# A change to a kernel

A Trainium2 kernel in raw Bass. Each change is traced through the code before it is run; then its result is given, and at the end why.

## The inputs

From the reference program:

~~~python
D_MODEL = 1024
BATCH = 1
SEQ = 256
DEPTH = 2
GRID_W = 64
CTX_LEN = 256
N_MIXERS = 2
N_ATTN_LAYERS = (DEPTH + 1) // 2
N_LRU_LAYERS = DEPTH // 2
HEAD_DIM = 64
N_HEADS = 16
N_KV_HEADS = 4
GROUP = N_HEADS // N_KV_HEADS
WINDOW = 128
ATTN_BLOCK = 128
ROPE_THETA = 10000.0
D_RNN = 1280
LRU_BLOCKS = 16
LRU_BLOCK_W = D_RNN // LRU_BLOCKS
CONV_W = 4
CONV_LEFT = 2
LRU_C = 8.0
N_EXPERTS = 64
TOP_K = 8
N_GROUPS = 8
TOPK_GROUPS = 4
D_EXPERT = 256
ROUTED_SCALE = 2.5
MOE_BLOCK = 128
RMS_EPS = 1e-6
kernel_name = 'hybrid_swa_sink_rglru_moe_dit'
~~~

The reference program's inputs, by name, type and shape:

~~~text
x: float32 [1, 256, 1024]
c: float32 [1, 1024]
ctx: float32 [1, 256, 1024]
c_ctx: float32 [1024]
ada_w: float32 [2, 1024, 6144]
ada_b: float32 [2, 6144]
norm1_g: float32 [2, 1024]
norm2_g: float32 [2, 1024]
attn_w_qkv: float32 [1, 1024, 1536]
attn_w_o: float32 [1, 1024, 1024]
attn_sink: float32 [1, 16]
lru_w_in: float32 [1, 1024, 2560]
lru_conv_w: float32 [1, 4, 1280]
lru_conv_b: float32 [1, 1280]
lru_wa: float32 [1, 2, 16, 80, 80]
lru_ba: float32 [1, 2, 1280]
lru_wx: float32 [1, 2, 16, 80, 80]
lru_bx: float32 [1, 2, 1280]
lru_lam: float32 [1, 2, 1280]
lru_w_out: float32 [1, 1280, 1024]
moe_router_w: float32 [2, 1024, 64]
moe_router_bias: float32 [2, 64]
moe_w_gate: float32 [2, 64, 1024, 256]
moe_w_up: float32 [2, 64, 1024, 256]
moe_w_down: float32 [2, 64, 256, 1024]
shared_w_gate: float32 [2, 1024, 256]
shared_w_up: float32 [2, 1024, 256]
shared_w_down: float32 [2, 256, 1024]
final_g: float32 [1024]
~~~

## The kernel

This version passes the check below. Parts that the changes do not touch are left out, as marked.

~~~python
import math
import concourse.bass as bass
from concourse import mybir
from contextlib import ExitStack
F32 = mybir.dt.float32
BF16 = mybir.dt.bfloat16
F32R = mybir.dt.float32r
I32 = mybir.dt.int32
U32 = mybir.dt.uint32
ALU = mybir.AluOpType
ACT = mybir.ActivationFunctionType
AX = mybir.AxisListType
P = 128
D = 1024
KD = D // P
SEQ = 256
CTX = 256
TOK = SEQ + CTX
LAT_TILES = SEQ // P
TILES = TOK // P
NMOD = 6
SH1, SC1, GATE1, SH2, SC2, GATE2 = range(NMOD)
EPS = 1e-6
GRID_W = 64
ROPE_THETA = 10000.0
HEADS = 16
KV = 4
GROUP = HEADS // KV
HD = 64
QD = HEADS * HD
# ... lines 31 to 33 left out
SCALE = HD ** -0.5
NEG = -1e30
RNN = 1280
# ... lines 37 to 42 left out
TOPK = 8
GROUPS = 8
PER_GROUP = EXPERTS // GROUPS
# ... lines 46 to 59 left out
FIELD = {}
# ... lines 61 to 65 left out
class Chain:
    def __init__(self, eng, sem):
        self.eng, self.sem, self.n = eng, sem, 0
# ... lines 69 to 74 left out
class Core:
    def __init__(self, nc, stack, ins, table, out):
        self.nc, self.stack, self.ins, self.out = nc, stack, ins, out
        self.table_dram = table
        self.mod_rows = nc.dram_tensor("mod_rows", (2, 2, NMOD * D), F32, kind="Internal").ap()
        self.h2_rows = nc.dram_tensor("h2_rows", (TOK, D), F32, kind="Internal").ap()
        self.y_rows = nc.dram_tensor("y_rows", (TOK * TOPK, D), F32, kind="Internal").ap()
        self.mod_layer = 0
        self.sems = []
    def sem(self, name):
        self.sems.append(self.nc.alloc_semaphore(name=name))
        return self.sems[-1]
# ... lines 87 to 92 left out
    def mod_slots(self, first, n):
        return self.mods[:, first:first + n, :] if first < 8 else self.mods_rest[:, first - 8:first - 8 + n, :]
    def mod(self, t, m):
        return self.mod_slots(MOD_SLOT[self.mod_layer][t // LAT_TILES][m], 1)[:, 0, :]
    def mod_source(self, layer, stream, a, b):
        rows = self.mod_rows[layer, stream, a * D:b * D]
        return rows.partition_broadcast(P).rearrange("p (m d) -> p m d", d=D)
# ... lines 100 to 186 stand in the diff
                dve.wait_ge(x_in, 48)
# ... lines 188 to 211 stand in the diff
        self.squared, self.rooted = g.sem(tag + "_squared"), g.sem(tag + "_rooted")
        self.steps, self.ready = g.sem(tag + "_steps"), g.sem(tag + "_ready")
    def act(self, act, t):
# ... lines 215 to 217 left out
        act.activation(g.root[:, t:t + 1], g.sumsq[:, t:t + 1], ACT.Sqrt, bias=g.eps[:, 0:1], scale=1.0 / D).then_inc(self.rooted, 1)
    def dve(self, dve, t):
        g, h = self.g, self.g.h[:, t, :]
        dve.wait_ge(self.rooted, t + 1)
        dve.reciprocal(g.rstd[:, t:t + 1], g.root[:, t:t + 1]).then_inc(self.steps, 1)
        dve.wait_ge(self.steps, 2 * t + 1 if self.shift else t + 1)
        rows = dve.scalar_tensor_tensor(h, g.x[:, t, :], g.rstd[:, t:t + 1], self.gain(t), ALU.mult, ALU.mult)
        if self.shift is None:
            rows.then_inc(self.ready, 1)
            return
        rows.then_inc(self.steps, 1)
        dve.wait_ge(self.steps, 2 * t + 2)
        dve.tensor_tensor(h, h, self.shift(t), ALU.add).then_inc(self.ready, 1)
def qkv_phase(g, qT, kT, v):
    nc, ins = g.nc, g.ins
    PAIRS = HEADS // 2
    CH = 256
    NCH = QKV // CH
    HALF_Q = QD // 2
    with ExitStack() as st:
        sb = lambda n, s, d=F32: st.enter_context(nc.sbuf_tensor(n, s, d))
        h_hi = sb("n1_h_hi", [P, KD, TOK], F32R)
        h_lo = sb("n1_h_lo", [P, KD, TOK], F32R)
        w_hi = sb("qkv_w_hi", [P, 2, KD, CH], F32R)
        w_lo = sb("qkv_w_lo", [P, 2, KD, CH], F32R)
# ... lines 243 to 248 stand in the diff
        w_first = [g.sem(f"qkv_w_first{m}") for m in range(WPARTS)]
        hturned, h_high, h_split, hi_s, lo_s = (g.sem("qkv_" + n) for n in ("hturned", "h_high", "h_split", "hi_s", "lo_s"))
# ... lines 251 to 254 left out
        BANKS = 3
        on_dve = lambda n: jobs[n][1] < LAT_TILES and jobs[n][0] < NCH - 1
# ... lines 257 to 262 stand in the diff
        with nc.Block() as block:
            @block.sync
            def _(sp):
                src = ins["attn_w_qkv"][0].rearrange("(p k) n -> p k n", k=KD)
                for n, (c, k0, k1) in enumerate(parts):
# ... lines 268 to 270 left out
                    if c < NCH - 2:
                        half, a = divmod(c, 2)
                        for s in range(2):
                            c0 = half * HALF_Q + s * (HALF_Q // 2) + a * (CH // 2)
                            sp.dma_start(w[:, c % 2, k0:k1, s * (CH // 2):(s + 1) * (CH // 2)],
                                         src[:, k0:k1, c0:c0 + CH // 2]).then_inc(done, 16)
                    else:
                        sp.dma_start(w[:, c % 2, k0:k1, :], src[:, k0:k1, c * CH:(c + 1) * CH]).then_inc(done, 16)
            def chunk_loaded(c):
                return 16 * sum((2 if b < NCH - 2 else 1) for b in range(1, c + 1) if b % 2 == c % 2)
            def turned_out(copy, m, done):
                kind, i = chunks[m]
                ps = g.ps[:, 6 + m % 2, :]
                if kind == "q":
                    copy(qT[:, i, :], ps).then_inc(done, 1)
                else:
                    copy(kT[0:HD, i, 0, :], ps[0:HD, :]).then_inc(done, 1)
# ... lines 288 to 323 left out
            def _(dve):
                chain = Chain(dve, chain_s)
                def rows_low(t):
                    for b in range(2):
                        dve.wait_ge(h_high, 2 * t + b + 1)
                        part = (slice(None), slice(4 * b, 4 * b + 4), slice(t * P, (t + 1) * P))
# ... lines 330 to 345 left out
                halves = lambda a: a.rearrange("p (h x s f) -> p h x s f", x=2, s=2, f=HD // 4)
                for n, (c, t) in enumerate(jobs):
# ... lines 348 to 352 left out
                    c0, s0 = (FIELD[f][0] + t * HD for f in ("rope_c", "rope_s"))
# ... lines 354 to 356 left out
                    chain.done(dve.tensor_tensor(heads(out), heads(ps), cos, ALU.mult))
                    for s in range(2):
                        last = chain.done(dve.tensor_tensor(halves(rot)[:, :, :, s, :], halves(ps)[:, :, :, 1 - s, :],
                                                            sin[:, None, :, s, :].to_broadcast([P, nh, 2, HD // 4]), ALU.mult))
# ... lines 361 to 366 stand in the diff
                    turned_out(dve.tensor_copy, m, turned_v)
# ... lines 368 to 373 stand in the diff
                    if t:
                        pe.wait_ge(h_split, 2 * t)
                    for k in range(KD):
                        last = pe.transpose(g.ps[:, k // 4, (k % 4) * P:(k % 4 + 1) * P], g.h[:, t, k::KD], g.ident)
                    last.then_inc(hturned, 1)
                turn_rows(0)
                for n, (c, t) in enumerate(jobs):
# ... lines 381 to 385 left out
                    for k in range(KD):
# ... lines 387 to 390 left out
                        tok = slice(t * P, (t + 1) * P)
                        for m, (h, wp) in enumerate(((h_hi, w_hi), (h_lo, w_hi), (h_hi, w_lo))):
                            cols = wp[:, c % 2, k, :]
                            if c < NCH - 2:
                                cols = cols.rearrange("p (s g d) -> p g s d", s=2, d=HD)
# ... lines 396 to 401 stand in the diff
                    if m >= 2:
                        pe.wait_ge(turned_a if m % 2 else turned_v, m // 2)
                    for t in range(TILES):
                        src = qk[:, t, (QD if kind == "k" else 0) + i * P:(QD if kind == "k" else 0) + (i + 1) * P]
                        last = pe.transpose(g.ps[:, 6 + m % 2, t * P:(t + 1) * P], src, g.ident)
                    last.then_inc(turned, 1)
def attention_phase(g, qT, kT, v, o):
    nc, ins = g.nc, g.ins
# ... lines 410 to 414 left out
    with ExitStack() as st:
        sb = lambda n, s, d=F32: st.enter_context(nc.sbuf_tensor(n, s, d))
# ... lines 417 to 427 left out
        HALF = HEADS // 2
        with nc.Block() as block:
            @block.sync
            def _(sp):
                sp.dma_start(sink[:], ins["attn_sink"][0].partition_broadcast(P)).then_inc(sink_in, 16)
# ... lines 433 to 479 left out
                def finish(n):
                    t, hs = n // 2, slice(n % 2 * HALF, (n % 2 + 1) * HALF)
                    dve.wait_ge(biased, HALF * (n + 1))
                    dve.tensor_tensor(sinkexp[:, t, hs], nbias[:, t, hs], sink[:, hs], ALU.add).then_inc(sink_arg, 1)
                    dve.wait_ge(sink_exp, n + 1)
                    dve.wait_ge(exped, HALF * (n + 1))
                    chain.link(dve.tensor_tensor(rowsum[:, t, hs], rowsum[:, t, hs], sinkexp[:, t, hs], ALU.add))
                    chain.link(dve.reciprocal(rowsum[:, t, hs], rowsum[:, t, hs]))
                    dve.wait_ge(mixed, HALF * (n + 1))
                    dve.tensor_tensor(o[:, t, n % 2 * 512:(n % 2 + 1) * 512].rearrange("p (h d) -> p h d", d=HD),
                                      g.ps[:, O_BANK + n % 2, :].rearrange("p (h d) -> p h d", d=HD),
                                      rowsum[:, t, hs, None].to_broadcast([P, HALF, HD]), ALU.mult).then_inc(o_evac, 1)
# ... lines 492 to 511 left out
            def _(act):
# ... lines 513 to 522 left out
                for u in range(len(units) + AHEAD):
                    if u < len(units):
# ... lines 525 to 530 left out
                        act.activation(prob[:, u % S_BANKS, k0:TOK], g.ps[:, u % S_BANKS, k0:TOK], ACT.Exp,
                                       bias=nbias[:, t, hd:hd + 1], scale=SCALE, accum_out=rowsum[:, t, hd:hd + 1]).then_inc(exped, 1)
                    if u >= LAG and (u - LAG) % 2 == 1 and u - LAG < len(units):
                        copy(u - LAG)
# ... lines 535 to 541 stand in the diff
        sb = lambda n, s, d=F32: st.enter_context(nc.sbuf_tensor(n, s, d))
# ... lines 543 to 549 stand in the diff
        w_ready = [g.sem(f"{tag}_w_ready{i}") for i in range(nk // WG)]
        turned, done, h_stored = g.sem(tag + "_turned"), g.sem(tag + "_done"), g.sem(tag + "_h_stored")
        hturned, hT_done = g.sem(tag + "_hturned"), g.sem(tag + "_hT_done")
        g.h_stored, g.h_stores = h_stored, tiles
        norm = NormRows(g, tag + "_n2", lambda t: g.mod(t, SH2), lambda t: g.mod(t, SC2))
# ... lines 555 to 568 stand in the diff
                    if rows > kp:
                        sp.wait_ge(padded[i % 2], i // 2 + 1)
                    sp.dma_start(w[0:kp, WG * i:WG * (i + 1), :], w_dram[:, WG * i:WG * (i + 1), :]).then_inc(w_ready[i], 16)
                for t in range(tiles):
                    sp.wait_ge(norm.ready, t + 1)
                    sp.dma_start(g.h2_rows[t * P:(t + 1) * P, :], g.h[:, t, :]).then_inc(h_stored, 16)
            @block.tensor
            def _(pe):
                def turn_rows(t):
                    pe.wait_ge(norm.ready, t + 1)
# ... lines 579 to 582 left out
                    last.then_inc(hturned, 1)
# ... lines 584 to 591 left out
                for t in range(tiles):
# ... lines 593 to 597 left out
                    for k in range(nk):
                        if t == 0 and k % WG == 0:
                            pe.wait_ge(w_ready[k // WG], 16)
                        for j in range(2):
# ... lines 602 to 607 stand in the diff
                turn_rows(tiles - 1)
            @block.scalar
            def _(act):
                for dst, stream, r0, r1 in late_mods:
                    act.dma_start(g.mod_slots(dst, r1 - r0), g.mod_source(g.mod_layer, stream, r0, r1)).then_inc(mod_in, 16)
                if src is not None:
# ... lines 614 to 617 left out
                def rows_turned(t):
                    act.wait_ge(hturned, t + 1)
# ... lines 620 to 622 left out
                for t in range(tiles):
                    act.wait_ge(added, t + 1)
# ... lines 625 to 630 left out
            def _(dve):
                if src is not None:
                    for t in range(tiles):
                        dve.wait_ge(turned, t + 1)
                        dve.tensor_copy(srcT[:, KD // 2:KD, t * P:(t + 1) * P],
                                        g.ps[:, 1, :].rearrange("p (k c) -> p k c", c=P)).then_inc(turned_v, 1)
                if rows > kp:
# ... lines 638 to 643 stand in the diff
                    dve.wait_ge(done, t + 1)
                    if t >= 2:
                        dve.wait_ge(added, t - 1)
                    y = g.ps[:, 4 + 2 * (t % 2):6 + 2 * (t % 2), :].rearrange("p a b -> p (a b)")
                    dve.tensor_tensor(gated[:, t % 2, :], y, g.mod(t, GATE1), ALU.mult).then_inc(gated_s, 1)
# ... lines 649 to 654 stand in the diff
        self.slot = sb(n + "slot", [P, tiles, EXPERTS])
        self.entry = sb(n + "entry", [P, tiles, EXPERTS, 3])
        self.expert = sb(n + "expert", [1, NBMAX], I32)
        self.count = sb(n + "count", [1, 1], I32)
class ExpertWeights:
    def __init__(self, g, sb, layer):
        ins, tag = g.ins, f"m{layer}_"
        self.wgu = sb(tag + "wgu", [P, 2, 2, KD, FE])
        self.wd = sb(tag + "wd", [P, 2, KF, D])
        self.wgu_in = [g.sem(f"{tag}wgu_in{q}") for q in range(2)]
        self.wd_in = [g.sem(f"{tag}wd_in{q}") for q in range(2)]
        self.gate_up_w = [ins[n][layer].rearrange("e (p k) f -> e p k f", k=KD) for n in ("moe_w_gate", "moe_w_up")]
        self.down_w = ins["moe_w_down"][layer].rearrange("e (p j) d -> e p j d", j=KF)
# ... lines 668 to 676 left out
class PairWeights:
    def __init__(self, g, sb, layer):
        ins, tag = g.ins, f"m{layer}_"
        self.wgu = sb(tag + "wgu", [P, 2, 2, KD, FE])
        self.wd = sb(tag + "wd", [P, 2, KF, D])
        self.gate_in, self.up_in, self.down_in = (g.sem(f"{tag}{n}_in") for n in ("gate", "up", "down"))
        self.gate_w, self.up_w = (ins[n][layer].rearrange("e (p k) f -> e p k f", k=KD) for n in ("moe_w_gate", "moe_w_up"))
        self.down_w = ins["moe_w_down"][layer].rearrange("e (p j) d -> e p j d", j=KF)
# ... lines 685 to 697 left out
def route_phase(g, layer, tiles, routes, weights):
    nc, ins = g.nc, g.ins
    tag = f"r{layer}"
    E, S = EXPERTS, slots_of(tiles)
    full = tiles * P // S
    with ExitStack() as st:
        sb = lambda n, s, d=F32: st.enter_context(nc.sbuf_tensor(f"{tag}_{n}", s, d))
        sem = lambda n: g.sem(f"{tag}_{n}")
# ... lines 706 to 713 left out
        gated = g.h[:, 2, :]
# ... lines 715 to 734 left out
        w_in, wgu_in, wd_in = sem("w_in"), sem("wgu_in"), sem("wd_in")
# ... lines 736 to 744 left out
            def _(sp):
                sp.dma_start(wr[:], ins["moe_router_w"][layer].rearrange("(p k) e -> p k e", k=KD)).then_inc(w_in, 16)
                sp.dma_start(rbias[:], ins["moe_router_bias"][layer].partition_broadcast(P)).then_inc(w_in, 16)
                sp.dma_start(wgu[:, 0, :, :], ins["shared_w_gate"][layer].rearrange("(p k) f -> p k f", k=KD)).then_inc(wgu_in, 16)
                sp.dma_start(wgu[:, 1, :, :], ins["shared_w_up"][layer].rearrange("(p k) f -> p k f", k=KD)).then_inc(wgu_in, 16)
                sp.dma_start(wd[:], ins["shared_w_down"][layer].rearrange("(p j) d -> p j d", j=KF)).then_inc(wd_in, 16)
                sp.wait_ge(g.h_stored, 16 * g.h_stores)
                weights.prefetch(sp)
# ... lines 753 to 807 left out
            def _(act):
                act.wait_ge(routed, 1)
                act.activation(score[:], g.ps[:, ROUTER, 0:tiles * E].rearrange("p (t e) -> p t e", e=E), ACT.Sigmoid).then_inc(scored, 1)
                for t in range(tiles):
                    act.wait_ge(gu_done, t + 1)
                    act.activation(act_g[:, t, :], g.ps[:, GU + t, 0:FE], ACT.Silu).then_inc(silued, 1)
                for t in range(tiles):
                    act.wait_ge(turned, t + 1)
                    if t >= 2:
                        act.wait_ge(y_done, t - 1)
                    act.activation(hidT[:, t % 2, :, :], g.ps[:, ROUTER, 0:FE].rearrange("p (j c) -> p j c", c=P), ACT.Copy).then_inc(hidT_s, 1)
# ... lines 819 to 906 left out
def expert_phase(g, layer, tiles, routes, weights):
    nc, ins = g.nc, g.ins
    tag = f"m{layer}"
    S = slots_of(tiles)
    last_token, last_row = tiles * P - 1, tiles * P * TOPK - 1
    with ExitStack() as st:
        sb = lambda n, s, d=F32: st.enter_context(nc.sbuf_tensor(f"{tag}_{n}", s, d))
        sem = lambda n: g.sem(f"{tag}_{n}")
# ... lines 915 to 1205 left out
def expert_pair_phase(g, layer, tiles, routes, weights):
    nc = g.nc
    tag = f"m{layer}"
    S = slots_of(tiles)
    last_token, last_row = tiles * P - 1, tiles * P * TOPK - 1
    half = (slice(0, S), slice(S, 2 * S))
    with ExitStack() as st:
        sb = lambda n, s, d=F32: st.enter_context(nc.sbuf_tensor(f"{tag}_{n}", s, d))
        sem = lambda n: g.sem(f"{tag}_{n}")
# ... lines 1215 to 1307 left out
                def project(i, a, loaded, done):
                    pe.wait_ge(loaded, 32 * i + 32)
                    pe.sem_inc(issue, 1)
                    for k in range(KD):
                        for s in range(2):
                            last = pe.matmul(g.ps[half[s], GU, a * FE:(a + 1) * FE], xT[:, k, half[s]], wgu[:, s, a, k, :],
                                             start=(k == 0), stop=(k == KD - 1))
                    last.then_inc(done, 1)
# ... lines 1316 to 1417 left out
def combine_phase(g, layer, tiles):
    nc = g.nc
    tag = f"c{layer}"
    H = D // 2
    jobs = [(t, h) for t in range(tiles) for h in range(2)]
    with ExitStack() as st:
        sb = lambda n, s, d=F32: st.enter_context(nc.sbuf_tensor(f"{tag}_{n}", s, d))
        rows = sb("rows", [P, 4, TOPK, H])
        total = sb("total", [P, 2, H])
        rows_in = [g.sem(f"{tag}_rows_in{q}") for q in range(4)]
        summed, pe_summed, scaled = g.sem(f"{tag}_summed"), g.sem(f"{tag}_pe_summed"), g.sem(f"{tag}_scaled")
        src = g.y_rows[0:tiles * P * TOPK, :].rearrange("(t p k) d -> t p k d", p=P, k=TOPK)
        added, mod_in, stored = g.sem(f"{tag}_added"), g.sem(f"{tag}_mod_in"), g.sem(f"{tag}_stored")
# ... lines 1431 to 1457 left out
            def _(pe):
                for t in range(tiles):
                    pe.wait_ge(rows_in[2 * (t % 2)], 16 * (t // 2 + 1))
                    if t >= 2:
                        pe.wait_ge(scaled, 2 * (t - 1))
                    for k in range(TOPK):
                        last = pe.matmul(g.ps[:, t % 2, :], g.ident, rows[:, 2 * (t % 2), k, :], start=(k == 0), stop=(k == TOPK - 1))
                    last.then_inc(pe_summed, 1)
            @block.scalar
            def _(act):
                for t in range(tiles):
                    act.wait_ge(added, 2 * (t + 1))
                    norm.act(act, t)
# ... lines 1471 to 1492 left out
BA, BX, LAM, CW, CB = 0, 2, 4, 6, 10
def lru_in_phase(g, par, uc, gate, hsum):
    nc, ins = g.nc, g.ins
    CH = 320
    CB_BLOCKS = CH // RW
# ... lines 1498 to 1500 left out
    with ExitStack() as st:
        sb = lambda n, s, d=F32: st.enter_context(nc.sbuf_tensor(n, s, d))
# ... lines 1503 to 1506 left out
        spare = g.mods[:].rearrange("p m d -> p (m d)")
# ... lines 1508 to 1512 left out
        w_ready = [g.sem(f"li_w_ready{q}") for q in range(2)]
        w_first = [g.sem(f"li_w_first{m}") for m in range(WPARTS)]
        hturned, h_high, h_split, hi_s, lo_s = (g.sem("li_" + n) for n in ("hturned", "h_high", "h_split", "hi_s", "lo_s"))
        par_in, par_turned, par_s = g.sem("li_par_in"), g.sem("li_par_turned"), g.sem("li_par_s")
        done, evac, turned, padded = g.sem("li_done"), g.sem("li_evac"), g.sem("li_turned"), g.sem("li_padded")
        padz, chain_s, conv, tap0 = g.sem("li_padz"), g.sem("li_chain"), g.sem("li_conv"), g.sem("li_tap0")
        order = list(range(RNN // CH, 2 * RNN // CH)) + list(range(RNN // CH))
        U = RNN // CH
# ... lines 1521 to 1531 left out
        with nc.Block() as block:
            @block.sync
            def _(sp):
                src = ins["lru_w_in"][0].rearrange("(p k) n -> p k n", k=KD)
                for n, (i, k0, k1) in enumerate(parts):
                    if i >= 2:
                        sp.wait_ge(lo_s, part_of(i - 2) + 1 if i > 2 else WPARTS)
                    sp.dma_start(w[:, i % 2, k0:k1, :], src[:, k0:k1, order[i] * CH:(order[i] + 1) * CH]).then_inc(
                        w_first[n] if i == 0 else w_ready[i % 2], 16)
            @block.gpsimd
            def _(pool):
                for i, name in enumerate(("lru_ba", "lru_bx", "lru_lam")):
                    pool.dma_start(praw[32 * i:32 * i + 32, 0, :], ins[name][0].rearrange("d (n c) -> (d n) c", c=RW)).then_inc(par_in, 16)
                pool.dma_start(praw[0:64, 1, :], ins["lru_conv_w"][0].rearrange("j (n c) -> (j n) c", c=RW)).then_inc(par_in, 16)
                pool.dma_start(praw[64:80, 1, :], ins["lru_conv_b"][0].rearrange("(n c) -> n c", c=RW)).then_inc(par_in, 16)
                pool.memset(upad, 0.0).then_inc(padz, 1)
                pool.wait_ge(padz, 1)
                pool.memset(uc[64:RP, :, :], 0.0).then_inc(padz, 1)
# ... lines 1550 to 1589 left out
            def _(act):
# ... lines 1591 to 1608 left out
                for n, (i, t) in enumerate(jobs):
# ... lines 1610 to 1618 left out
                    for m in blocks_after[n]:
# ... lines 1620 to 1625 left out
                        act.activation(uc[0:RW, m, :].rearrange("p (s c) -> p s c", s=2), upad[:, q, :, 0:SEQ], ACT.Identity,
                                       bias=col(CB, m), scale=col(CW, m)).then_inc(tap0, 1)
            @block.vector
            def _(dve):
                chain = Chain(dve, chain_s)
                def rows_low(t):
                    for b in range(2):
                        dve.wait_ge(h_high, 2 * t + b + 1)
                        part = (slice(None), slice(4 * b, 4 * b + 4), slice(t * P, (t + 1) * P))
# ... lines 1635 to 1664 left out
def lru_scan_phase(g, par, uc, gate, hsum):
    nc, ins = g.nc, g.ins
    IG = 4
    blocks = [(d, ch) for d in range(2) for ch in range(RB)]
# ... lines 1669 to 1675 stand in the diff
        wa = sb("wa", [RP, 2 * RB, RW])
# ... lines 1677 to 1679 left out
        r = g.mods[0:RW, :, :].rearrange("p m d -> p (m d)").rearrange("p (n c) -> p n c", c=TOK)[:, 0:SLOTS, :]
# ... lines 1681 to 1685 left out
        back = g.h[0:RW, 3, 2 * CTX:D].rearrange("p (b c) -> p b c", c=SEQ)
        w_in, wa_padded = [sem("w_in0"), sem("w_in1")], sem("wa_padded")
        w_done, zs, ln_s, chain_s = sem("w_done"), sem("zs"), sem("ln_s"), sem("chain")
# ... lines 1689 to 1694 stand in the diff
                for d in range(2):
                    for dst, name, zeroed in ((wa, "lru_wa", wa_padded), (wx, "lru_wx", padded)):
# ... lines 1697 to 1702 stand in the diff
                    if ch == 0:
                        pe.wait_ge(w_in[d], 32)
                    if j >= GB:
                        pe.wait_ge(sig, 2 * (j - GB + 1))
# ... lines 1707 to 1713 stand in the diff
                            c0 = (n % 2) * SEQ + t * P
                            last = pe.transpose(g.ps[0:RW, m, c0:c0 + P], gate[:, t, n * RW:(n + 1) * RW], g.ident)
                    last.then_inc(gturned, 1)
            @block.scalar
            def _(act):
# ... lines 1719 to 1723 left out
                def sigmoids(gi):
                    for j in groups[gi]:
# ... lines 1726 to 1730 left out
                        act.activation(r[:, j % SLOTS, :], g.ps[0:RW, 2 * (j % GB), :], ACT.Sigmoid, bias=col(BA)).then_inc(sig, 1)
                        if j >= IG:
                            act.wait_ge(bus, j - IG + 1)
                        act.activation(ig[:, j % IG, :], g.ps[0:RW, 2 * (j % GB) + 1, :], ACT.Sigmoid, bias=col(BX)).then_inc(sig, 1)
# ... lines 1735 to 1754 left out
            def _(pool):
                for n, t in enumerate((wx, hsum)):
                    pool.memset(t[64:RP, :, :], 0.0).then_inc(padded, 1)
                    pool.wait_ge(padded, n + 1)
                for j in range(len(blocks)):
                    n = j % SLOTS
                    pool.wait_ge(exps, 2 * j + 1)
                    if j >= 2:
                        pool.wait_ge(omts, j - 1)
                    pool.tensor_tensor(sq[:, j % 2, :], a[:, n, :], a[:, n, :], ALU.mult).then_inc(sqs, 1)
            @block.vector
            def _(dve):
# ... lines 1767 to 1785 left out
                def inputs(gi):
                    for j in groups[gi]:
                        dve.wait_ge(sig, 2 * j + 2)
                        dve.tensor_tensor(bu[:, j % SLOTS, :], ig[:, j % IG, :], uc[0:RW, blocks[j][1], :], ALU.mult).then_inc(bus, 1)
                def complements(gi):
                    for j in groups[gi]:
                        dve.wait_ge(exps, 2 * j + 2)
                        dve.wait_ge(sqs, j + 1)
                        dve.scalar_tensor_tensor(r[:, j % SLOTS, :], sq[:, j % 2, :], 1.0, r[:, j % SLOTS, :], ALU.add, ALU.mult).then_inc(omts, 1)
                def recur(gi):
                    for j in groups[gi]:
# ... lines 1797 to 1801 left out
                        lat, ctx = slice(0, SEQ), slice(SEQ, TOK)
                        if d == 0:
                            chain.link(dve.tensor_tensor_scan(hc[:, j % 2, :], A[:, ctx], B[:, ctx], 0.0, ALU.mult, ALU.add))
                            dve.tensor_tensor_scan(hsum[0:RW, ch, :], A[:, lat], B[:, lat], hc[:, j % 2, CTX - 1:CTX], ALU.mult, ALU.add).then_inc(scans, 1)
                        else:
                            rev = lambda v: v[:, ::-1]
                            chain.link(dve.tensor_tensor_scan(rev(hc[:, j % 2, :]), rev(A[:, ctx]), rev(B[:, ctx]), 0.0, ALU.mult, ALU.add))
                            chain.link(dve.tensor_tensor_scan(rev(back[:, j % 2, :]), rev(A[:, lat]), rev(B[:, lat]), hc[:, j % 2, 0:1], ALU.mult, ALU.add))
                            dve.tensor_tensor(hsum[0:RW, ch, :], hsum[0:RW, ch, :], back[:, j % 2, :], ALU.add).then_inc(scans, 1)
                inputs(0)
                for gi in range(len(groups)):
                    complements(gi)
# ... lines 1814 to 1819 stand in the diff
                    both = hsum[0:RW, 2 * m:2 * m + 2, :]
                    dve.tensor_tensor(both, both, g.ps[0:RW, m, :].rearrange("p (n c) -> p n c", n=2), ALU.mult).then_inc(gated, 1)
def backbone(nc, ins, table, out):
    with ExitStack() as stack:
        g = Core(nc, stack, ins, table, out)
        sb = lambda n, s, d=F32: stack.enter_context(nc.sbuf_tensor(n, s, d))
        g.table = sb("table", [P, TABLE_W])
        g.x = sb("x_stream", [P, TILES, D])
        g.ident_bf, g.before_bf, g.ones_bf = (sb(n, [P, P], BF16) for n in ("ident_bf", "before_bf", "ones_bf"))
        g.mask_bf = sb("mask_bf", [P, LAT_TILES * SEQ], BF16)
# ... lines 1830 to 1835 stand in the diff
        g.sumsq, g.root, g.rstd = (sb(n, [P, TILES]) for n in ("sumsq", "root", "rstd"))
        g.mods = sb("mods", [P, 8, D])
        with ExitStack() as layer:
            g.mods_rest = layer.enter_context(nc.sbuf_tensor("mods_rest", [P, 4, D], F32))
            ada_phase(g)
            turned = ExitStack()
            with ExitStack() as att:
                sb = lambda n, s, d=F32: att.enter_context(nc.sbuf_tensor(n, s, d))
                qT = sb("qT", [P, HEADS // 2, TOK])
                kT = sb("kT", [P, KV // 2, 2, TOK])
                v = sb("v", [P, TILES, KVD])
                qkv_phase(g, qT, kT, v)
# ... lines 1848 to 1854 stand in the diff
                route_phase(g, 0, TILES, routes, weights)
# ... lines 1856 to 1859 left out
        with ExitStack() as layer:
# ... lines 1861 to 1905 left out
    for layer, tiles in enumerate((TILES, LAT_TILES)):
# ... lines 1907 to 1913 left out
    row = (tok // GRID_W).astype(f)[:, None] * inv
# ... lines 1915 to 1921 left out
def kernel(**inputs):
# ... lines 1923 to 1927 left out
    arrays, ins = {}, {}
    for name in _INS:
        a = _np.ascontiguousarray(inputs[name])
        arrays[f"in_{name}"] = a
        ins[name] = nc.dram_tensor(f"in_{name}", a.shape, _mybir.dt.from_np(a.dtype), kind="ExternalInput").ap()
    arrays["in_table"] = shape_table()
    table = nc.dram_tensor("in_table", arrays["in_table"].shape, F32, kind="ExternalInput").ap()
# ... lines 1935 to 1938 left out
~~~

## The check

Each version is built for the chip and then run in the instruction-level simulator with its race detector on. The run must end, and the outputs must be finite and agree with the reference within bounds. A version can fail by a data race, a semaphore race, a deadlock, NaN or inf, wrong values, a read of memory that it has not written, or a refusal by the build. The simulator fills memory that was never written with NaN and refuses most reads of bytes that still belong to an earlier tile. The race detector takes semaphore waits and drains, with what follows from them, as order. Queue order serves between TensorE's matmuls and transposes, except in the row-tile case below; on another engine it does not order a compute instruction's write after an earlier compute instruction's read, whatever the distance. It also counts as data races, when nothing orders them, two engines on one PSUM bank and 32-partition quadrant, reads included; two matmuls from different row tiles of one tiling mode into one bank and quadrant; and two Pool instructions in which different Q7 cores both read or both write the same 16 partitions, the cores being counted from each operand's start partition. A wait on an engine's compute instruction covers its earlier compute instructions. Most reads of SBUF or PSUM bytes last written under another tensor's name are refused, padding included.

## Change 1, to the kernel above

~~~diff
--- before.py
+++ after.py
@@ -100,87 +100,113 @@
     def field(self, name, rows=P):
         a, b = FIELD[name]
         return self.table[0:rows, a:b]
+class AdaGroups:
+    W = 2 * D
+    TILES = 4
+    def __init__(self, g, tag, groups, bank, w, row, gains):
+        self.g, self.groups, self.bank, self.bufs = g, groups, bank, len(w)
+        self.count = len(groups) * KD
+        self.w, self.row, self.gains = w, row, gains
+        bufs = self.bufs
+        self.w_in = [g.sem(f"{tag}_w_in{i}") for i in range(bufs)]
+        self.small, self.used, self.added = g.sem(tag + "_small"), g.sem(tag + "_used"), g.sem(tag + "_added")
+        self.ready, self.stored = g.sem(tag + "_ready"), g.sem(tag + "_stored")
+    def scaled(self, n):
+        part = self.groups[n][1]
+        return {0: (slice(64, 128), "norm1_g", 2), 2: (slice(0, 64), "norm2_g", 0)}.get(part)
+    def smalls(self):
+        return sum(4 + (2 if self.scaled(n) else 0) for n in range(len(self.groups)))
+    def load_small(self, q):
+        ins = self.g.ins
+        for n, (layer, part) in enumerate(self.groups):
+            for j in range(self.TILES):
+                c0 = part * self.W + j * 512
+                q.dma_start(self.row[32 * j:32 * j + 32, n, :], ins["ada_b"][layer, c0:c0 + 512].partition_broadcast(32)).then_inc(self.small, 16)
+            if self.scaled(n):
+                _, name, first = self.scaled(n)
+                for j in range(2):
+                    rows = slice(32 * (first + j), 32 * (first + j) + 32)
+                    q.dma_start(self.gains[rows, :], ins[name][layer, j * 512:j * 512 + 512].partition_broadcast(32)).then_inc(self.small, 16)
+    def load(self, q, m):
+        n, k = divmod(m, KD)
+        layer, part = self.groups[n]
+        if m >= self.bufs:
+            q.wait_ge(self.used, m - self.bufs + 1)
+        src = self.g.ins["ada_w"][layer].rearrange("(p k) n -> p k n", k=KD)[:, k, part * self.W:(part + 1) * self.W]
+        q.dma_start(self.w[m % self.bufs], src).then_inc(self.w_in[m % self.bufs], 16)
+    def project(self, pe, m):
+        n, k = divmod(m, KD)
+        if k == 0 and n:
+            pe.wait_ge(self.added, n)
+        pe.wait_ge(self.w_in[m % self.bufs], 16 * (m // self.bufs + 1))
+        for j in range(self.TILES):
+            last = pe.matmul(self.g.ps[32 * j:32 * j + 32, self.bank, :], self.g.cs[:, k, :], self.w[m % self.bufs][:, j * 512:(j + 1) * 512],
+                             start=(k == 0), stop=(k == KD - 1))
+        last.then_inc(self.used, 1)
+    def finish(self, dve, n):
+        dve.wait_ge(self.small, 16 * self.smalls())
+        dve.wait_ge(self.used, KD * (n + 1))
+        dve.tensor_tensor(self.row[:, n, :], self.g.ps[:, self.bank, :], self.row[:, n, :], ALU.add).then_inc(self.added, 1)
+        dve.wait_ge(self.added, n + 1)
+        if self.scaled(n):
+            r = self.scaled(n)[0]
+            dve.scalar_tensor_tensor(self.row[r, n, :], self.row[r, n, :], 1.0, self.gains[r, :], ALU.add, ALU.mult).then_inc(self.ready, 1)
+        else:
+            dve.sem_inc(self.ready, 1)
+    def store(self, q, n):
+        layer, part = self.groups[n]
+        q.wait_ge(self.ready, n + 1)
+        for s in range(2):
+            for j in range(self.TILES):
+                c0 = part * self.W + j * 512
+                q.dma_start(self.g.mod_rows[layer, s:s + 1, c0:c0 + 512], self.row[32 * j + s:32 * j + s + 1, n, :]).then_inc(self.stored, 16)
+    def wait_stored(self, q, n):
+        q.wait_ge(self.stored, 16 * 2 * self.TILES * (n + 1))
 def ada_phase(g):
     nc, ins = g.nc, g.ins
-    HALF = NMOD * D // 2
-    BUFS = 4
-    NB = HALF // 512
     with ExitStack() as st:
         sb = lambda n, s, d=F32: st.enter_context(nc.sbuf_tensor(n, s, d))
-        wbuf = sb("ada_wbuf", [P, BUFS, HALF])
         craw = sb("ada_craw", [P, 2, KD])
-        cs = sb("ada_cs", [P, KD, 2])
-        row = sb("ada_row", [2, 2, HALF])
-        bias = sb("ada_bias", [2, 2, HALF])
-        gains = sb("ada_gains", [2, 2, D])
-        w_ready = [g.sem(f"ada_w_ready{i}") for i in range(BUFS)]
-        small = [g.sem(f"ada_small{i}") for i in range(2)]
-        c_ready, c_silu, used, bank_done = g.sem("ada_c_ready"), g.sem("ada_c_silu"), g.sem("ada_used"), g.sem("ada_bank_done")
-        evac, row_ready, mod_in = g.sem("ada_evac"), g.sem("ada_row_ready"), g.sem("mod_in0")
-        stored, x_in, consts = g.sem("ada_stored"), g.sem("x_in"), g.sem("consts")
-        tiles = [(l, h, k) for l in range(2) for h in range(2) for k in range(KD)]
-        halves = [(l, h) for l in range(2) for h in range(2)]
-        part = lambda h: slice(h * HALF, (h + 1) * HALF)
+        wbuf, arow, again = sb("ada0_w", [P, KD, 2 * D]), sb("ada0_row", [P, 1, 512]), sb("ada0_gains", [P, 512])
+        ada = AdaGroups(g, "ada0", [(0, 0)], 0, [wbuf[:, m, :] for m in range(KD)], arow, again)
+        c_ready, c_silu, cs_clear = g.sem("ada_c_ready"), g.sem("ada_c_silu"), g.sem("ada_cs_clear")
+        mod_in, x_in, consts = g.sem("mod_in0"), g.sem("x_in"), g.sem("consts")
         norm = NormRows(g, "n1", lambda t: g.mod(t, SH1), lambda t: g.mod(t, SC1))
         with nc.Block() as block:
             @block.sync
             def _(sp):
                 sp.dma_start(craw[:, 0, :], ins["c"].rearrange("o (p k) -> p (o k)", k=KD)).then_inc(c_ready, 16)
                 sp.dma_start(craw[:, 1, :], ins["c_ctx"].rearrange("(p k) -> p k", k=KD)).then_inc(c_ready, 16)
-                for n, (l, h, k) in enumerate(tiles):
-                    if n >= BUFS:
-                        half, chunk = divmod(n - BUFS, KD)
-                        if chunk == KD - 1:
-                            sp.wait_ge(bank_done, NB * (half + 1))
-                        else:
-                            sp.wait_ge(used, (KD - 1) * half + chunk + 1)
-                    src = ins["ada_w"][l].rearrange("(p k) n -> p k n", k=KD)[:, k, part(h)]
-                    sp.dma_start(wbuf[:, n % BUFS, :], src).then_inc(w_ready[n % BUFS], 16)
+                for m in range(ada.count):
+                    ada.load(sp, m)
+                ada.store(sp, 0)
+                ada.wait_stored(sp, 0)
+                for stream in range(2):
+                    sp.dma_start(g.mod_slots(2 * stream, 2), g.mod_source(0, stream, SH1, SC1 + 1)).then_inc(mod_in, 16)
             @block.gpsimd
             def _(pool):
+                ada.load_small(pool)
+                pool.dma_start(g.x[:, 0:LAT_TILES, :], ins["x"][0].rearrange("(t p) d -> p t d", p=P)).then_inc(x_in, 16)
+                pool.dma_start(g.x[:, LAT_TILES:TILES, :], ins["ctx"][0].rearrange("(t p) d -> p t d", p=P)).then_inc(x_in, 16)
                 pool.dma_start(g.table[:], g.table_dram).then_inc(x_in, 16)
-                for n, (l, h) in enumerate(halves):
-                    if n == 2:
-                        pool.dma_start(g.x[:, 0:LAT_TILES, :], ins["x"][0].rearrange("(t p) d -> p t d", p=P)).then_inc(x_in, 16)
-                        pool.dma_start(g.x[:, LAT_TILES:TILES, :], ins["ctx"][0].rearrange("(t p) d -> p t d", p=P)).then_inc(x_in, 16)
-                    if n >= 2:
-                        pool.wait_ge(row_ready, n - 1)
-                    pool.dma_start(bias[:, n % 2, :], ins["ada_b"][l, part(h)].partition_broadcast(2)).then_inc(small[n % 2], 16)
-                    pool.dma_start(gains[:, n % 2, :], ins["norm2_g" if h else "norm1_g"][l].partition_broadcast(2)).then_inc(small[n % 2], 16)
             @block.scalar
             def _(act):
                 act.wait_ge(c_ready, 32)
+                act.wait_ge(cs_clear, 1)
                 for s in range(2):
-                    act.activation(cs[:, :, s], craw[:, s, :], ACT.Silu).then_inc(c_silu, 1)
+                    act.activation(g.cs[:, :, s], craw[:, s, :], ACT.Silu).then_inc(c_silu, 1)
                 act.wait_ge(consts, 1)
                 act.wait_ge(x_in, 48)
                 for t in range(TILES):
                     norm.act(act, t)
-                for n, (l, h) in enumerate(halves):
-                    act.wait_ge(row_ready, n + 1)
-                    act.dma_start(g.mod_rows[l, :, part(h)], row[:, n % 2, :]).then_inc(stored, 16)
-                    if l == 0:
-                        act.wait_ge(stored, 16 * (n + 1))
-                        for dst, stream, a, b in MOD_LOADS[h]:
-                            act.dma_start(g.mod_slots(dst, b - a), g.mod_source(0, stream, a, b)).then_inc(mod_in, 16)
-                act.wait_ge(stored, 16 * len(halves))
-                act.wait_ge(mod_in, 16 * (len(MOD_LOADS[0]) + len(MOD_LOADS[1])))
             @block.tensor
             def _(pe):
                 pe.wait_ge(c_silu, 2)
-                for n, (l, h, k) in enumerate(tiles):
-                    pe.wait_ge(w_ready[n % BUFS], 16 * (n // BUFS + 1))
-                    for j in range(NB):
-                        if k == 0 and n:
-                            pe.wait_ge(evac, NB * (n // KD - 1) + j + 1)
-                        last = pe.matmul(g.ps[0:2, j, :], cs[:, k, :], wbuf[:, n % BUFS, j * 512:(j + 1) * 512],
-                                         start=(k == 0), stop=(k == KD - 1))
-                        if k == KD - 1:
-                            last.then_inc(bank_done, 1)
-                    if k < KD - 1:
-                        last.then_inc(used, 1)
+                for m in range(ada.count):
+                    ada.project(pe, m)
             @block.vector
             def _(dve):
+                dve.memset(g.cs[:], 0.0).then_inc(cs_clear, 1)
                 dve.memset(g.eps[:], EPS).then_inc(consts, 1)
                 dve.memset(g.ones_bf[:], 1.0)
                 dve.memset(g.ones[:], 1.0)
@@ -188,24 +214,12 @@
                 dve.tensor_copy(g.ident_bf[:], g.ident)
                 dve.tensor_copy(g.mask_bf[:], g.field("mask"))
                 dve.tensor_copy(g.before_bf[:], g.field("before"))
-                for n in range(len(halves)):
-                    dve.wait_ge(small[n % 2], 32 * (n // 2 + 1))
-                    if n >= 2:
-                        dve.wait_ge(stored, 16 * (n - 1))
-                    for j in range(NB):
-                        cols = slice(j * 512, (j + 1) * 512)
-                        dve.wait_ge(bank_done, NB * n + j + 1)
-                        dve.tensor_tensor(row[:, n % 2, cols], g.ps[0:2, j, :], bias[:, n % 2, cols], ALU.add).then_inc(evac, 1)
-                    dve.wait_ge(evac, NB * (n + 1))
-                    r = row[:, n % 2, D:2 * D]
-                    dve.scalar_tensor_tensor(r, r, 1.0, gains[:, n % 2, :], ALU.add, ALU.mult).then_inc(row_ready, 1)
-                    if n == 1:
-                        dve.wait_ge(mod_in, 16 * (len(MOD_LOADS[0]) + len(MOD_LOADS[1])))
-                        for t in range(TILES):
-                            norm.dve(dve, t)
-MOD_LOADS = [[(0, 0, 0, 3), (5, 1, 0, 3)], [(3, 0, 3, 5), (8, 0, 5, 6), (9, 1, 3, 6)]]
+                ada.finish(dve, 0)
+                dve.wait_ge(mod_in, 32)
+                for t in range(TILES):
+                    norm.dve(dve, t)
 MOD_LOADS1 = [(0, 0, 0, 2), (6, 1, 0, 2), (2, 0, 2, 6)]
-MOD_SLOT = [([0, 1, 2, 3, 4, 8], [5, 6, 7, 9, 10, 11]), ([0, 1, 2, 3, 4, 5], [6, 7])]
+MOD_SLOT = [([0, 1, 4, 5, 8, 9], [2, 3, 6, 7, 10, 11]), ([0, 1, 2, 3, 4, 5], [6, 7])]
 class NormRows:
     def __init__(self, g, tag, shift, gain):
         self.g, self.shift, self.gain = g, shift, gain
@@ -243,6 +257,10 @@
         w = qT[:].rearrange("p m c -> p (m c)").rearrange("p (q k c) -> p q k c", q=2, c=CH)
         qk = sb("qk", [P, TILES, QD + KVD])
         rot = g.h[:, 0, 0:CH]
+        wide = lambda a: a.rearrange("p m d -> p (m d)")
+        ada = AdaGroups(g, "ada1", [(0, 1), (0, 2)], 5, [wide(g.mods[:, 0:2, :]), wide(g.mods[:, 2:4, :]), wide(g.h[:, 2:4, :])],
+                        g.h[:, 1, :].rearrange("p (n c) -> p n c", c=512), g.h[:, 0, 512:1024])
+        g.mod_in = g.sem("mod_in1")
         w_ready = [g.sem(f"qkv_w_ready{q}") for q in range(2)]
         WPARTS = 4
         KW = KD // WPARTS
@@ -257,6 +275,7 @@
         count = lambda n, dve: sum(on_dve(m) == dve for m in range(n + 1))
         parts = [(0, m * KW, (m + 1) * KW) for m in range(WPARTS)] + [(c, 0, KD) for c in range(1, NCH)]
         part_of = lambda c: WPARTS + c - 1
+        ada_after = {4 + m + 2 * (m // KD): m for m in range(ada.count)}
         chunks = [("q", m) for m in range(PAIRS)] + [("k", m) for m in range(KV // 2)]
         def evacuated(eng, n):
             eng.wait_ge(evac_v if on_dve(n) else evac_a, count(n, on_dve(n)))
@@ -361,6 +380,9 @@
                     dve.wait_ge(chain_s, last)
                     dve.tensor_tensor(out, out, rot, ALU.add).then_inc(evac_v, 1)
                     dve.wait_ge(evac_v, count(n, True))
+                    if n == 4 + KD:
+                        ada.finish(dve, 0)
+                ada.finish(dve, 1)
                 dve.wait_ge(kz, 1)
                 for m in range(0, len(chunks), 2):
                     dve.wait_ge(turned, m + 1)
@@ -368,6 +390,15 @@
             @block.gpsimd
             def _(pool):
                 pool.memset(kT[:], 0.0).then_inc(kz, 1)
+                pool.wait_ge(hturned, TILES)
+                ada.load_small(pool)
+                for m in range(ada.count):
+                    ada.load(pool, m)
+                for n in range(2):
+                    ada.store(pool, n)
+                    ada.wait_stored(pool, n)
+                    for stream in range(2):
+                        pool.dma_start(g.mod_slots(4 + 4 * n + 2 * stream, 2), g.mod_source(0, stream, 2 + 2 * n, 4 + 2 * n)).then_inc(g.mod_in, 16)
             @block.tensor
             def _(pe):
                 def turn_rows(t):
@@ -396,6 +427,8 @@
                             last = pe.matmul(g.ps[:, 2 + n % BANKS, 0:CH], h[:, k, tok], cols,
                                              start=(k == 0 and m == 0), stop=(k == KD - 1 and m == 2))
                     last.then_inc(projected, 1)
+                    if n in ada_after:
+                        ada.project(pe, ada_after[n])
                 pe.wait_ge(evac_a, count(len(jobs) - 1, False))
                 pe.wait_ge(evac_v, count(len(jobs) - 1, True))
                 for m, (kind, i) in enumerate(chunks):
@@ -535,7 +568,7 @@
                     if u % HALF == 4 and u >= HALF and u < len(units):
                         sink_terms(u // HALF - 1)
                 sink_terms(len(units) // HALF - 1)
-def project_phase(g, tag, w_dram, kp, nk, tiles, srcT=None, src=None):
+def project_phase(g, tag, w_dram, kp, nk, tiles, srcT=None, src=None, spare=None):
     rows = kp if srcT is None else srcT.shape[0]
     nc = g.nc
     with ExitStack() as st:
@@ -543,7 +576,7 @@
         w = sb(tag + "_w", [rows, nk, D])
         if srcT is None:
             srcT = sb(tag + "_srcT", [P, KD, tiles * P])
-        gated = sb(tag + "_gated", [P, 2, D])
+        gated = src[:, 0:2, :] if src is not None else sb(tag + "_gated", [P, 2, D])
         WG = 2
         late_mods = MOD_LOADS1[2:] if g.mod_layer else []
         mod_in = g.sem(tag + "_mod_in")
@@ -555,14 +588,26 @@
         turned_a, turned_v = g.sem(tag + "_turned_act"), g.sem(tag + "_turned_dve")
         gated_s, added = g.sem(tag + "_gated_s"), g.sem(tag + "_added")
         padded = [g.sem(f"{tag}_padded{i}") for i in range(2)]
+        ada = None
+        if spare:
+            qs, ks, vs = spare
+            bufs = [qs[:, 4 * m:4 * m + 4, :].rearrange("p m c -> p (m c)") for m in range(2)] + [ks[:].rearrange("p a b c -> p (a b c)")]
+            ada = AdaGroups(g, "ada2", [(1, 0)], 2, bufs, vs[:, 0:2, :].rearrange("p a b -> p (a b)")[:, None, :],
+                            vs[:, 2:4, :].rearrange("p a b -> p (a b)"))
         with nc.Block() as block:
             def pad(eng, first):
                 for i in range(first, nk // WG, 2):
                     eng.memset(w[64:rows, WG * i:WG * (i + 1), :], 0.0).then_inc(padded[first], 1)
-            if rows > kp:
-                @block.gpsimd
-                def _(pool):
+            @block.gpsimd
+            def _(pool):
+                if rows > kp:
                     pad(pool, 1)
+                if ada:
+                    ada.load_small(pool)
+                    for m in range(ada.count):
+                        ada.load(pool, m)
+                    ada.store(pool, 0)
+                    ada.wait_stored(pool, 0)
             @block.sync
             def _(sp):
                 for i in range(nk // WG):
@@ -602,6 +647,9 @@
                             last = pe.matmul(g.ps[:, 4 + 2 * (t % 2) + j, :], srcT[:, k, t * P:(t + 1) * P],
                                              w[:, k, j * 512:(j + 1) * 512], start=(k == 0), stop=(k == nk - 1))
                     last.then_inc(done, 1)
+                    if ada:
+                        for m in range(2 * t, 2 * t + 2):
+                            ada.project(pe, m)
                     if t >= 2:
                         turn_rows(t - 2)
                 turn_rows(tiles - 2)
@@ -638,6 +686,8 @@
                     pad(dve, 0)
                 if late_mods:
                     dve.wait_ge(mod_in, 16 * len(late_mods))
+                else:
+                    dve.wait_ge(g.mod_in, 64)
                 for t in range(tiles):
                     if t:
                         norm.dve(dve, t - 1)
@@ -649,6 +699,8 @@
                     dve.wait_ge(gated_s, t + 1)
                     dve.tensor_tensor(g.x[:, t, :], g.x[:, t, :], gated[:, t % 2, :], ALU.add).then_inc(added, 1)
                 norm.dve(dve, tiles - 1)
+                if ada:
+                    ada.finish(dve, 0)
 class Routes:
     def __init__(self, sb, layer, tiles):
         n = f"l{layer}_"
@@ -1669,7 +1721,7 @@
     sizes = (4,) * 7 + (2, 2)
     groups = [range(sum(sizes[:i]), sum(sizes[:i + 1])) for i in range(len(sizes))]
     SLOTS = 2 * max(sizes)
-    GB = 4
+    GB = 3
     with ExitStack() as st:
         sb = lambda n, s, d=F32: st.enter_context(nc.sbuf_tensor("ls_" + n, s, d))
         sem = lambda n: g.sem("ls_" + n)
@@ -1689,6 +1741,9 @@
         rates, sig, bus, exps, sqs, omts, roots, scans = (sem(n) for n in ("rates", "sig", "bus", "exps", "sqs", "omts", "roots", "scans"))
         gturned, gated, acts, padded = sem("gturned"), sem("gated"), sem("acts"), sem("padded")
         lam = par[:, LAM * RB:(LAM + 2) * RB]
+        arow, again = sb("ada_row", [P, 2, 512]), sb("ada_gains", [P, 512])
+        bufs = [part.rearrange("p m d -> p (m d)") for part in (g.mods[:, 4:6, :], g.mods[:, 6:8, :], g.x[:, LAT_TILES:TILES, :])]
+        ada = AdaGroups(g, "ada3", [(1, 1), (1, 2)], 7, bufs, arow, again)
         with nc.Block() as block:
             @block.sync
             def _(sp):
@@ -1697,6 +1752,12 @@
                         if d == 0:
                             sp.wait_ge(zeroed, 1)
                         sp.dma_start(dst[0:RW, d * RB:(d + 1) * RB, :], ins[name][0, d].rearrange("n c f -> c n f")).then_inc(w_in[d], 16)
+                ada.load_small(sp)
+                for m in range(ada.count):
+                    ada.load(sp, m)
+                for n in range(2):
+                    ada.store(sp, n)
+                ada.wait_stored(sp, 1)
             @block.tensor
             def _(pe):
                 for j, (d, ch) in enumerate(blocks):
@@ -1707,7 +1768,10 @@
                     b = 2 * (j % GB)
                     pe.matmul(g.ps[0:RW, b, :], wa[:, d * RB + ch, :], uc[:, ch, :], start=True, stop=True)
                     pe.matmul(g.ps[0:RW, b + 1, :], wx[:, d * RB + ch, :], uc[:, ch, :], start=True, stop=True).then_inc(w_done, 1)
+                    if j % 2:
+                        ada.project(pe, j // 2)
                 pe.wait_ge(sig, 2 * len(blocks))
+                pe.wait_ge(ada.added, 2)
                 for m in range(RB // 2):
                     for n in (2 * m, 2 * m + 1):
                         for t in range(LAT_TILES):
@@ -1814,6 +1878,9 @@
                     if gi + 1 < len(groups):
                         inputs(gi + 1)
                     recur(gi)
+                    if gi == 2:
+                        ada.finish(dve, 0)
+                ada.finish(dve, 1)
                 dve.wait_ge(scans, len(blocks))
                 for m in range(RB // 2):
                     dve.wait_ge(gturned, m + 1)
@@ -1830,6 +1897,7 @@
         g.ones = sb("ones", [P, P])
         g.eps = sb("eps", [P, 1])
         g.ps = stack.enter_context(nc.psum_tensor("ps", [P, 8, 512], F32))
+        g.cs = sb("c_silu", [P, KD, 32])
         g.ident = g.field("ident")
         g.h = sb("h", [P, TILES, D])
         g.junk = sb("squares", [P, D], BF16)
@@ -1848,7 +1916,7 @@
                 o = sb("o", [P, TILES, QD])
                 attention_phase(g, qT, kT, v, o)
                 g.turned_rows(turned, "hT0", TILES)
-                project_phase(g, "ao", ins["attn_w_o"][0].rearrange("(p k) n -> p k n", k=KD), P, KD, TILES, src=o)
+                project_phase(g, "ao", ins["attn_w_o"][0].rearrange("(p k) n -> p k n", k=KD), P, KD, TILES, src=o, spare=(qT, kT, v))
             with ExitStack() as moe:
                 sb = lambda n, s, d=F32: moe.enter_context(nc.sbuf_tensor(n, s, d))
                 routes, weights = Routes(sb, 0, TILES), ExpertWeights(g, sb, 0)
~~~

### Trace

1. Hunks in order.
- `AdaGroups` computes 2048 modulation columns per group on four 32-row column tiles. `ada_phase` handles group (0,0) in bank 0 with 8 buffers.
- The `MOD_SLOT` table changes. `qkv_phase` runs ada1, groups (0,1) and (0,2), in bank 5. Its buffers are `g.mods` 0:4 and `g.h` 2:4, its rows are `g.h` 1, and its gains are in half of `g.h` 0.
- `project_phase` runs ada2, group (1,0), in bank 2 over qT, kT and v, and aliases `gated` onto `o[:, 0:2]`.
- `lru_scan_phase` sets `GB = 3` and runs ada3, groups (1,1) and (1,2), in bank 7. `backbone` adds `g.cs` [P, 8, 32].

2. Shapes and columns. W = 2048, so tile j holds columns 512j to 512j+511 of its part. Part 0 is SH1 (j = 0, 1) and SC1 (j = 2, 3), and its gain uses rows 64:128 with `first = 2`. Part 2 is SC2 (j = 0, 1) and GATE2, with rows 0:64 and `first = 0`. Each norm half lands on its SC rows. `store` takes rows 32j+s, and `cs` columns 0 and 1 are the two streams. The layout agrees.

3. Is the column-tiled matmul legal? Output starts are 0, 32, 64 and 96 with M = 32, K = 128 and N = 512 fp32, which is one bank. The Trainium skill's TensorE page gives those four start partitions as the column tiles. Its PSUM page says `first_mm` clears only the quadrants written, so four starts in one bank do not clear each other. The row tile is the same for all four. M fills each quadrant, so `finish` reads 128 written partitions. Its one PSUM input is paired with an SBUF row, and the later `scalar_tensor_tensor` has both SBUF inputs starting at 64 or both at 0.

4. Are the unused 30 columns of `g.cs` defined? `dve.memset(g.cs[:], 0.0)` increments `cs_clear`, ACT waits for it before writing columns 0 and 1, and PE waits `c_silu` 2. Defined and ordered.

5. Semaphores of `AdaGroups`. `small` is waited only at its total: 4 + 4 + 2 = 10 DMAs, 160, for ada1, and 6 DMAs, 96, for ada0. `w_in` has one DMA in flight per buffer: load m = 3 with three buffers waits `used` 1, and m = 15 waits `used` 13. `stored` is 128 per group. In qkv the second store follows `wait_stored(0)`. In the scan both stores are issued and only 256 is waited. No intermediate value is relied on.

6. The single bank across groups. `project` at k = 0 of group 1 waits `added` 1, which the reading `tensor_tensor` increments. The in-place second operation waits `added` n+1. The `sem_inc` branch follows the same wait, so it cannot announce an unfinished row.

7. `ada_phase` loads slots 0,1 and 2,3 from parts SH1 and SC1 after `wait_stored`; DVE waits `mod_in` 32 before `norm.dve`. The new table has SH1/SC1 at 0,1 and 2,3. In qkv, n = 0 loads slots 4 and 6 with rows 2:4, and n = 1 loads 8 and 10 with rows 4:6. These match [0,1,4,5,8,9] and [2,3,6,7,10,11]. Four DMAs make 64, which `dve.wait_ge(g.mod_in, 64)` in the layer 0 projection takes.

8. qkv buffers. Could pool overwrite `g.h` before PE transposes it? `pool.wait_ge(hturned, TILES)` precedes all ada1 loads. `rot` is columns 0:256 of h tile 0, while the gains use 512:1024. Slots 0:4 hold SH1/SC1, which only the finished norm used. Banks: transposes 0,1; jobs 2 to 4; chunks 6,7. Bank 5 is free.

9. qkv schedule. NCH = 6 and 4 tiles give 24 jobs. `ada_after` maps m = 0 to n = 4, m = 7 to n = 11, m = 8 to n = 14, m = 15 to n = 21, all below 24. DVE finishes group 0 at n = 12. The construction of `jobs` is left out; in chunk-major order n = 12 is (3, 0), which `on_dve` accepts. All rows are then turned by job 3, before the first projection. PE can reach job 14 without `added`, so no cycle.

10. Projection. Does `gated` overwrite `o` before it is transposed? DVE first loops `dve.wait_ge(turned, t + 1)` through t = 3, so all source transposes are over. ada2 buffers: 4·512 = 2048 from qT, 2·2·512 = 2048 from kT, and 512 each for row and gains from v. m runs 2t, 2t+1, reaching 7. Source evacuation shows bank 1 and the outputs take 4 to 7. The banks of the h-row transposes are in lines 579 to 582, left out, so bank 2 cannot be confirmed from print.

11. Scan banks. GB = 3 uses banks 0 to 5, with the reads and the wait written with the same `GB`. Bank 7 is reused by the gate transposes at m = 7, behind `pe.wait_ge(ada.added, 2)`.

12. Scan schedule. Projections are at odd j, m = 0 to 15 for 32 blocks. At j = 17 PE waits `added` 1; DVE gives it after `recur(2)`. `inputs(3)` before that needs only blocks to 15, whose projection m = 7 has no DVE wait. Could ACT need block 17 first? Group 4 reuses r slots 0 to 3, held by group 2, so its sigmoids belong after group 2's work. No cycle shows.

13. Scan memory. `r` covers 8·512 floats, slots 0 to 3; ada3 takes 4 to 7 and the context half of `g.x`, which layer 1's two-tile phases do not use. The homes of `a` and `bu` are left out. Layer 1 rows 2:6 are read in the following projection, after `sp` waited 256.

14. Space and semaphores. `g.cs` adds 1 KiB everywhere, the scan adds 6 KiB more, `ada_phase` shrinks and the projection drops 8 KiB. About 28 more semaphores are allocated; the Trainium skill gives 256, and the current total or any freeing is in left-out lines.

15. Forecast: no printed line yields a failure. The riskiest new access is the overwrite of `g.h` by ada1, closed by `pool.wait_ge(hturned, TILES)`. Residual risk is the semaphore count, bank 2 and the unseen scan aliases. A pass is expected.

Verdict before the run: it passes the check (chance of passing: 72 in 100).

### Result

The version passed the check. It also gave the right result on a Trainium2 chip.

## Why change 1 passed

A near version deadlocked:

~~~text
DeadlockException: Deadlock detected!
simulate(): machine quiescent with 7 timeline(s) still parked — deadlock:
  Core 0: PE waits for DVE, DVE waits for ACT, ACT waits for PE.
  The program has branches, so an instruction said to be still to come may never run.
  Core 0: PE is stuck at I-7136 (EventSemaphore, just before kernel.py:143): ada3_added (Sem146) is 0 and must be >= 1. DVE I-8044 (TensorTensor, kernel.py:149) would add 1, but comes 83 instructions after I-7899, where DVE is stuck; 1 more instruction would add to it.
[cut]
~~~

From that version to this one:

~~~diff
--- before.py
+++ after.py
@@ -1879,5 +1879,5 @@
                         inputs(gi + 1)
                     recur(gi)
-                    if gi == 5:
+                    if gi == 2:
                         ada.finish(dve, 0)
                 ada.finish(dve, 1)
~~~

The easiest place to break was the scan's one-bank hand-over. `project` holds PE at `pe.wait_ge(self.added, n)` when m = 8, after block 17's own matmuls. DVE supplies that increment in `finish(dve, 0)`, which needs `used` 8, from m = 7 at block 15. `if gi == 2:` puts it after `recur(2)`. By then DVE has run `inputs(3)`, whose last wait is `sig` 32 for block 15, so it needs nothing behind PE's stop. `added` becomes 1 and block 18 follows.

The near version has `if gi == 5:`. DVE must first run `inputs(4)` in trip gi = 3, which needs blocks 16 to 19. Block 18's matmuls stand behind PE's wait, so `sig` 38 cannot arrive. The message reports PE stuck with `ada3_added` 0, needing 1, and the adding TensorTensor I-8044 coming 83 instructions after I-7899, where DVE is stuck. It gives the ring PE, DVE, ACT. DVE's wait is likely the `sig` wait of `inputs(4)`, since the cut text does not name it. The rule comes from the code and the message: each engine's stream stops at an unmet wait, so the increment must precede any wait that depends on work behind it. The passing version also gave the right result on the chip.

The trace in hindsight. Step 12 decided it: PE's wait at j = 17 is met after `recur(2)`, and `inputs(3)` needs only blocks to 15. It did not follow `inputs(4)`, which shows how little room that placement has, and step 15 ranked the `g.h` overwrite as riskiest instead. The sums of steps 5, 9 and 14 recount: 160 and 96, m = 8 at n = 14, 28 more semaphores. Steps 9, 10, 12, 13 and 14 rested partly on left-out lines: the `jobs` order, the banks of the h-row transposes, ACT's order, the scan aliases and the semaphore total. The result settles those doubts for this build and run.

To carry over. When a side job with one PSUM bank is woven into a pipelined loop, find the first main-loop wait that needs work behind the side job's PE wait, and check that the freeing instruction comes earlier on its engine.
